# A change to a kernel

A Trainium2 kernel in raw Bass. Each change is traced through the code before it is run; then its result is given, and at the end why.

## The inputs

From the reference program:

~~~python
D_MODEL = 1024
BATCH = 1
SEQ = 512
DEPTH = 2
DEC_BATCH = 8
DEC_SEQ = 8
PAST_LEN = 4096
PAGE_SIZE = 128
N_MIXERS = 2
N_HGRN_LAYERS = (DEPTH + 1) // 2
N_S5_LAYERS = DEPTH // 2
HGRN_HEAD_DIM = 128
HGRN_HEADS = D_MODEL // HGRN_HEAD_DIM
HGRN_CHUNK = 32
S5_GROUP_CH = 16
S5_GROUPS = D_MODEL // S5_GROUP_CH
S5_STATE = 64
S5_DT_MIN = 1e-3
S5_DT_MAX = 1e-1
D_FF = 2816
MACARON_SCALE = 0.5
EPS = 1e-6
GATE_FLOOR = 1e-30
kernel_name = "hgrn2_s5_macaron_hybrid_step"
_drawn_inputs = setup_inputs
def setup_inputs(seed: int = 0) -> dict:
    key = jax.random.key(seed)
    ks = iter(jax.random.split(key, 32))
    f32 = jnp.float32
    def nrm(shape, scale):
        return jax.random.normal(next(ks), shape, f32) * scale
    def gain(shape):
        return 1.0 + nrm(shape, 0.02)
    D, F = D_MODEL, D_FF
    G, GC, P = S5_GROUPS, S5_GROUP_CH, S5_STATE
    H, K = HGRN_HEADS, HGRN_HEAD_DIM
    NA, NB = N_HGRN_LAYERS, N_S5_LAYERS
    return {
        "x_prompt": nrm((BATCH, SEQ, D), 1.0),
        "x_sample": nrm((DEC_BATCH, DEC_SEQ, D), 1.0),
        "state_hgrn": nrm((NA, DEC_BATCH, H, K, K), 0.3),
        "state_s5_re": nrm((NB, DEC_BATCH, G, P), 0.1),
        "state_s5_im": nrm((NB, DEC_BATCH, G, P), 0.1),
        "ln_ffn1": gain((DEPTH, D)),
        "ffn1_w_in": nrm((DEPTH, D, 2 * F), D ** -0.5),
        "ffn1_w_out": nrm((DEPTH, F, D), F ** -0.5),
        "ln_mix": gain((DEPTH, D)),
        "ln_ffn2": gain((DEPTH, D)),
        "ffn2_w_in": nrm((DEPTH, D, 2 * F), D ** -0.5),
        "ffn2_w_out": nrm((DEPTH, F, D), F ** -0.5),
        "hgrn_lb_logits": nrm((DEPTH, D), 0.1),
        "hgrn_w_in": nrm((NA, D, 4 * D), D ** -0.5),
        "hgrn_gnorm": gain((NA, K)),
        "hgrn_w_out": nrm((NA, D, D), D ** -0.5),
        "s5_a_re": -0.5 + nrm((NB, G, P), 0.01),
        "s5_a_im": jnp.pi * jnp.arange(P, dtype=f32) + nrm((NB, G, P), 0.01),
        "s5_log_dt": jax.random.uniform(next(ks), (NB, G), f32, math.log(S5_DT_MIN), math.log(S5_DT_MAX)),
        "s5_b_re": nrm((NB, G, P, GC), (2 * GC) ** -0.5),
        "s5_b_im": nrm((NB, G, P, GC), (2 * GC) ** -0.5),
        "s5_c_re": nrm((NB, G, GC, P), (2 * P) ** -0.5),
        "s5_c_im": nrm((NB, G, GC, P), (2 * P) ** -0.5),
        "s5_d": nrm((NB, D), 1.0),
        "s5_w_glu": nrm((NB, D, 2 * D), D ** -0.5),
        "ln_final": gain((D,)),
    }
def setup_inputs(seed=0):
    import zlib
    import numpy as np
    out = dict(_drawn_inputs(seed))
    spreads = {}
    factors = {'ln_ffn1': 3.681,
     'ln_ffn2': 5.747,
     'hgrn_gnorm': 15.982,
     's5_a_re': 16.727,
     's5_c_re': 24.504,
     's5_c_im': 24.648,
     'ln_final': 7.822}
    for name, (base, spread) in spreads.items():
        noise = np.random.default_rng([zlib.crc32(name.encode()), seed]).standard_normal(out[name].shape)
        drawn = base * np.exp(spread * noise) if base else spread * noise
        out[name] = __import__('jax').numpy.asarray(drawn.astype(out[name].dtype))
    for name, factor in factors.items():
        out[name] = (out[name] * factor).astype(out[name].dtype)
    return out
~~~

## The kernel

This version passes the check below. Parts that the changes do not touch are left out, as marked.

~~~python
from contextlib import ExitStack
import concourse.bass as bass
from concourse import mybir
F32 = mybir.dt.float32
F32R = mybir.dt.float32r
I32 = mybir.dt.int32
U8 = mybir.dt.uint8
ALU = mybir.AluOpType
ACT = mybir.ActivationFunctionType
D_MODEL = 1024
SEQ = 512
DEC_BATCH = 8
DEC_SEQ = 8
D_FF = 2816
HEADS = 8
# ... lines 16 to 22 left out
T = SEQ + SAMPLE
# ... lines 24 to 26 left out
NK = D_MODEL // P
# ... lines 28 to 42 left out
class Phase:
    def __init__(self, kind, name, pairs, kt, cols, at):
        self.kind, self.name, self.pairs, self.kt, self.cols = kind, name, pairs, kt, cols
# ... lines 46 to 49 left out
    def last_use(self, j):
        end = self.tile0 + self.pairs * self.cols
        return (int(self.kind != "glu"), end - 1 + j) if self.cols == 2 else (j, end)
def phases():
    at = {"pair": 0, "tile": 0}
# ... lines 55 to 60 left out
    out.append(Phase("hgrn_in", ("hgrn", 0), HEADS, NK, 2, at))
    out.append(Phase("hgrn_out", ("hgrn", 0), NK // 2, NK, 1, at))
# ... lines 63 to 81 left out
def build_trunk(nc, x_prompt, x_sample, state_hgrn, state_s5_re, state_s5_im, ln_ffn1, ffn1_w_in, ffn1_w_out,
# ... lines 83 to 85 left out
    PH, END = phases()
# ... lines 87 to 100 left out
    h_hi = sb("h_hi", [P, NK, T], F32R)
    h_lo = sb("h_lo", [P, NK, T], F32R)
# ... lines 103 to 150 left out
    o_hi = sb("o_hi", [P, NK, T], F32R)
    o_lo = sb("o_lo", [P, NK, T], F32R)
# ... lines 153 to 157 left out
    v_pad = sb("v_t", [P, T_PAD])
    v_t = v_pad[:, 0:T]
    pre = sb("pre", [P, T])
# ... lines 161 to 194 left out
    def stacked(ct):
        half, c = divmod(ct, NK // 2)
        at = half * ST // 2 + (c % 2) * G_CT
# ... lines 198 to 213 left out
    with ctx:
# ... lines 215 to 268 left out
        vt_full = sem("vt_full")
# ... lines 270 to 286 left out
        o_ready = sem("o_ready")
# ... lines 288 to 322 left out
        up_at, at = {}, 0
        for p in PH:
            if p.kind == "up":
# ... lines 326 to 331 left out
        MAKES = {("down", ("ffn1_0", 1)): 1, ("hgrn_out", ("hgrn", 0)): 2, ("down", ("ffn2_0", 1)): 3,
# ... lines 333 to 350 left out
        def _(sp):
# ... lines 352 to 360 left out
            def w_source(ph, j, i):
                kind, (name, g) = ph.kind, ph.name
                if kind in ("up", "down"):
# ... lines 364 to 366 left out
                if kind == "up":
                    v = w_in[layer].rearrange("(k p) (a f c) -> p k a f c", p=P, a=2, c=P)
                    return [v[:, :, a, i * 2 + (f0 + j), :] for a in range(2)]
                if kind == "down":
                    v = w_out[layer, f0 * P:(f0 + ph.kt) * P].rearrange("(k p) (m c) -> p k m c", p=P, c=P)
                    return [v[:, :, i * 2 + j, :]]
                if kind == "hgrn_in":
                    v = hgrn_w_in[0].rearrange("(k p) (r h c) -> p k r h c", p=P, r=4, c=P)
                    return [v[:, :, 2 * j + a, i, :] for a in range(2)]
                if kind == "hgrn_out":
# ... lines 377 to 379 left out
            def load_pair(ph, i):
                for j in range(2):
# ... lines 382 to 388 left out
                    else:
                        for r in range(2):
                            k0, k1 = r * ph.kt // 2, (r + 1) * ph.kt // 2
                            sp.dma_start(dst[:, 0, k0:k1], src[0][:, k0:k1]).then_inc(w_dma[j], 16)
# ... lines 393 to 430 left out
            for ph in PH:
                makes_s5 = ph.kind == "down" and ph.name[0] == "ffn1_0"
                if ph.kind == "hgrn_in":
# ... lines 434 to 439 left out
                    with sp.Fori(1, HEADS // 2) as i:
# ... lines 441 to 446 left out
                elif makes_s5:
# ... lines 448 to 451 left out
                elif ph.kind == "glu":
# ... lines 453 to 475 left out
                    with sp.Fori(1, ph.pairs) as i:
                        load_pair(ph, i)
                elif ph.kind == "up" and ph.name[0] == "ffn2_0":
                    with sp.Fori(0, NK // 2) as i:
                        load_pair(ph, i)
                        spread_taps(i + ph.name[1] * (NK // 2))
                    with sp.Fori(NK // 2, ph.pairs) as i:
                        load_pair(ph, i)
                else:
                    if ph is PH[0]:
                        load_pair(ph, 0)
                    with sp.Fori(int(ph is PH[0]), ph.pairs) as i:
                        load_pair(ph, i)
                    if ph.kind == "hgrn_out":
                        for h in (HEADS - 2, HEADS - 1):
# ... lines 491 to 502 left out
            for b in range(2):
                sp.wait_ge(s_st[b], 32 * HEADS // 2 + 1)
# ... lines 505 to 524 left out
        def _(act):
# ... lines 526 to 532 left out
            def split(ph, j, i, prev, i_prev):
                if prev is not None:
                    if i_prev is None:
                        s, n = prev.last_use(j)
                        act.wait_ge(full[s], n)
                    elif prev.kind == "glu":
                        for s in range(2):
                            act.wait_ge(full[s], i_prev * 2 + (prev.tile0 + j + 1))
                    elif prev.cols == 2:
                        act.wait_ge(full[1], i_prev * 2 + (prev.tile0 + j + 1))
                    else:
                        act.wait_ge(full[j], i_prev + (prev.tile0 + 1))
                act.wait_ge(w_dma[j], i * 32 + (ph.pair0 * 32 + 32))
                nc.scalar.activation(w_hi[j][:, 0:ph.size], w_raw[j][:, 0:ph.size], ACT.Copy).then_inc(w_hi_done[j], 1)
            def split_next(n, ph, j, i, last):
                if j == 0:
                    if isinstance(i, int) and i == 0:
                        if n and ph.kind != "hgrn_out":
                            split(ph, 1, 0, PH[n - 1], None)
                    else:
                        split(ph, 1, i, ph, i - 1)
                elif not last:
                    split(ph, 0, i + 1, ph, i)
                elif n + 1 < len(PH) and (ph.kind, ph.name) not in MAKES:
                    split(PH[n + 1], 0, 0, ph, None)
            def split_ahead(n, ph, j, last):
                if last and j == 0 and n + 1 < len(PH) and (ph.kind, ph.name) in MAKES:
                    split(PH[n + 1], 0, 0, ph, None)
            def norm_tile(r, m, taken):
# ... lines 562 to 568 left out
                elif fill is not None:
                    nc.scalar.activation(cols(h_hi, m), cols(x, m), ACT.Copy, scale=vec[:, bass.ds(m + gain, 1)])\
# ... lines 571 to 579 left out
            for m in range(NK):
                if m == 2:
                    split(PH[0], 0, 0, None, None)
                if m == 5:
                    split(PH[0], 1, 0, None, None)
                norm_tile(0, m, (x_read, m + 1))
            def ffn_up(n, ph):
                base = up_at[ph.name]
                def unit(i, j, last=False):
                    u = i * 2 + (base + j)
                    t = i * 2 + (ph.tile0 + j)
                    split_next(n, ph, j, i, last)
                    if ph.name[1] == 0 and j == 0 and isinstance(i, int) and i == 0:
                        root(READS[(ph.kind, ph.name)])
                    act.wait_ge(free[0], t + 1)
                    act.wait_ge(g_full, u)
                    nc.scalar.activation(t_s[:], t_a[:], ACT.Silu).then_inc(silu_done, 1)
                    act.wait_ge(g_full, u + 1)
                    act.wait_ge(begun, 1)
                    nc.scalar.activation(cols(g_hi, i * 2 + j), t_g[:], ACT.Copy).then_inc(g_hi_done, 1)
                for j in range(2):
                    unit(0, j)
                with act.Fori(1, ph.pairs - 1) as i:
                    for j in range(2):
                        unit(i, j)
                for j in range(2):
                    unit(ph.pairs - 1, j, last=True)
            def ffn_down(n, ph):
# ... lines 608 to 614 stand in the diff
                            act.wait_ge(ct_full, ct + 1)
                            act.wait_ge(cpart_done, ct)
                            v = ps[:, 7, 0:2 * P].rearrange("p (q g c) -> p q g c", g=2, c=GROUP_CH)
                            o = c_t[:].rearrange("p r s c -> p (r s) c")
                            nc.scalar.activation(o[0:STATE], v[0:STATE, :, 0], ACT.Copy)
                            nc.scalar.activation(o[STATE:P], v[STATE:P, :, 1], ACT.Copy).then_inc(ct_done, 1)
                            act.wait_ge(bl_full, ct + 1)
                            act.wait_ge(wb_st_done, ct * 16)
                            for q in range(2):
                                ins = nc.scalar.activation(wb_st[:, q].rearrange("p s q -> p (s q)"), ps[:, 4 + q, :],
                                                           ACT.Copy)
                            ins.then_inc(wbst_done, 1)
                            act.wait_ge(wbst_done, ct + 1)
                            act.wait_ge(begun, 1)
                            act.dma_start(wb_d[ct], wb_st[:]).then_inc(wb_st_done, 16)
                        else:
                            act.wait_ge(cpart_done, ct + 1)
                            act.wait_ge(begun, 1)
                            act.dma_start(wc_d[ct].rearrange("p r s q -> p (r s) q"),
                                          c_pow[:, :, :, GROUP_CH:].rearrange("p r s q -> p (r s) q"))\
                               .then_inc(wc_st_done, 16)
                    split_ahead(n, ph, j, last)
# ... lines 637 to 650 left out
                with act.Fori(1, ph.pairs - 1) as i:
                    for j in range(2):
                        unit(i, j)
                for j in range(2):
                    unit(ph.pairs - 1, j, last=True)
            def hgrn(n_ph, ph):
                def project_f(n, b):
                    act.wait_ge(free[1], n * 2 + (ph.tile0 + 1))
                    nc.scalar.activation(k_t[b][:], pre[:], ACT.Sigmoid, scale=-1.0).then_inc(sig_done, 1)
                    if not isinstance(n, int) or n:
                        act.wait_ge(qk_done, n * LEVELS - (LEVELS - 2))
                    nc.scalar.activation(f_t[:], pre[:], ACT.Sigmoid).then_inc(sig_done, 1)
                def project_g(n, b):
                    act.wait_ge(free[1], n * 2 + (ph.tile0 + 2))
                    nc.scalar.activation(s_g[b][:], pre[:], ACT.Silu).then_inc(silu_g, 1)
                def take_turned(m, bank_done, dst, done):
                    act.wait_ge(bank_done, m + 1)
                    if not isinstance(m, int) or m:
# ... lines 669 to 671 left out
                def own_values(m):
                    act.wait_ge(vtok_done, m + 1)
                    if not isinstance(m, int) or m:
# ... lines 675 to 686 left out
                    ins.then_inc(decay_done, 1)
                def squares(m):
                    act.wait_ge(o_full, m + 1)
                    if not isinstance(m, int) or m:
                        act.wait_ge(og_done, m)
                    nc.scalar.activation(sq[:, 0:SEQ], ps[:, 5, :], ACT.Square)
                    nc.scalar.activation(sq[:, SEQ:T], ps[:, 4, 0:SAMPLE], ACT.Square).then_inc(osq_done, 1)
                def head_root(head):
                    act.wait_ge(r_full, head + 1)
                    nc.scalar.activation(halves(sq[:]), ps[:, 6:8, 0:HALF], ACT.Sqrt, scale=1.0 / P, bias=eps_t[:])\
                        .then_inc(osd_done, 1)
                def o_high(head):
                    if head is not None:
                        act.wait_ge(og_done, head + 1)
                        act.wait_ge(begun, 1)
                        nc.scalar.activation(cols(o_hi, head), ssq[:], ACT.Copy).then_inc(o_hi_done, 1)
                def step(n, b, m, turn, before, last=False):
                    if n is not None:
                        if isinstance(n, int) and n == 0:
                            split(ph, 1, 0, PH[n_ph - 1], None)
                            root(READS[(ph.kind, ph.name)])
                        else:
                            split(ph, 1, n, ph, n - 1)
                    elif m is not None:
# ... lines 711 to 716 stand in the diff
                        act.wait_ge(wb_st_done, 16 * NK)
                        act.wait_ge(wc_st_done, 16 * NK)
                        act.wait_ge(kz_st_done, 32 * NK)
                        take_turned(m, vt_full, v_tok, vtok_done)
                    if n is not None:
                        if last:
                            split(PH[n_ph + 1], 0, 0, ph, None)
                        else:
                            split(ph, 0, n + 1, ph, n)
                    if m is not None:
                        own_values(m)
# ... lines 728 to 734 stand in the diff
                step(0, 0, None, None, None)
                step(1, 1, 0, 0, None)
                with act.Fori(0, HEADS // 2 - 2) as i:
                    step(i * 2 + 2, 0, i * 2 + 1, i, i * 2)
                    step(i * 2 + 3, 1, i * 2 + 2, i + 1, i * 2 + 1)
                step(HEADS - 2, 0, HEADS - 3, HEADS // 2 - 2, HEADS - 4)
                step(HEADS - 1, 1, HEADS - 2, HEADS // 2 - 1, HEADS - 3, last=True)
                step(None, 0, HEADS - 1, HEADS // 2 - 1, HEADS - 2)
                step(None, 0, None, None, HEADS - 1)
            def s5(n, ph):
                root(4)
                act.wait_ge(sin_full, 1)
                for q in range(2):
                    v = ps[:, 6, 2 * P * q:2 * P * (q + 1)].rearrange("p (b s) -> p b s", s=ST)
                    ins = nc.scalar.activation(s5_s[:, q, :, PROMPT_BLOCKS:].rearrange("p s b -> p b s"), v, ACT.Copy)
                ins.then_inc(sin_done, 1)
                def take_v(ct):
                    act.wait_ge(v_full, ct + 1)
                    b = 4 + 2 * (ct % 2)
                    o = s5_v[:, :, ST_CT * ct:ST_CT * (ct + 1), :].rearrange("p r s n -> p r (s n)")
                    nc.scalar.activation(o, ps[:, b:b + 2, 0:HALF], ACT.Copy).then_inc(v_read, 1)
                for at in range(NK + 2):
# ... lines 757 to 821 left out
                def unit(i, j, last=False):
                    split_next(n, ph, j, i, last)
# ... lines 824 to 827 left out
                    split_ahead(n, ph, j, last)
# ... lines 829 to 831 left out
                with act.Fori(1, ph.pairs - 1) as i:
                    for j in range(2):
                        unit(i, j)
                for j in range(2):
                    unit(ph.pairs - 1, j, last=True)
            for n, ph in enumerate(PH):
                {"up": ffn_up, "down": ffn_down, "hgrn_in": hgrn, "hgrn_out": ffn_down, "glu": s5}[ph.kind](n, ph)
# ... lines 839 to 849 left out
        def _(dve):
            link = Chain(dve, dve_link)
            V = nc.vector
            def norm_tile(r, m):
                gain, fill = NORMS[r]
                if fill is not None:
                    dve.wait_ge(h_hi_done, m + (fill * NK + 1))
                    V.scalar_tensor_tensor(out=cols(h_lo, m), in0=cols(x, m), scalar=vec[:, bass.ds(m + gain, 1)],
                                           in1=f32(cols(h_hi, m)), op0=ALU.mult, op1=ALU.subtract).then_inc(h_ready, 1)
# ... lines 859 to 861 left out
            def rest(ph, j, i):
                dve.wait_ge(w_hi_done[j], i + (ph.pair0 + 1))
                n = ph.size
                V.tensor_tensor(w_lo[j][:, 0:n], w_raw[j][:, 0:n], f32(w_hi[j][:, 0:n]), ALU.subtract)\
                    .then_inc(w_ready[j], 1)
            def rest_next(n, ph, j, i, last):
                if j == 0:
                    if not (isinstance(i, int) and i == 0) or ph.kind != "hgrn_out" and n:
                        rest(ph, 1, i)
                elif not last:
                    rest(ph, 0, i + 1)
                elif n + 1 < len(PH):
                    rest(PH[n + 1], 0, 0)
# ... lines 875 to 886 left out
            for m in range(NK + 1):
# ... lines 888 to 894 left out
                if m == 3:
                    rest(PH[0], 0, 0)
                if m == 6:
                    rest(PH[0], 1, 0)
# ... lines 899 to 1066 left out
            def ffn_up(n, ph):
                base = up_at[ph.name]
                if (ph.kind, ph.name) in READS:
                    reciprocal(READS[(ph.kind, ph.name)])
                def unit(i, j, last=False):
                    u = i * 2 + (base + j)
                    t = i * 2 + (ph.tile0 + j)
                    rest_next(n, ph, j, i, last)
# ... lines 1075 to 1086 left out
                if ph is PH[0]:
# ... lines 1088 to 1091 left out
                    bounds()
                    unit(1, 1)
                    step_sizes()
                    unit(2, 0)
                    lambda_bar()
                    unit(2, 1)
                    b_factor()
                    unit(3, 0)
                    powers()
                    unit(3, 1)
                    first = 4
                with dve.Fori(first, ph.pairs - 1) as i:
                    for j in range(2):
                        unit(i, j)
                for j in range(2):
                    unit(ph.pairs - 1, j, last=True)
            def down(n, ph):
                r = MAKES.get((ph.kind, ph.name))
                pieces = ph.kind == "down" and ph.name[0] == "ffn1_0"
                if r is not None:
                    if ph.kind == "hgrn_out":
                        dve.wait_ge(o_ready, HEADS)
# ... lines 1114 to 1120 stand in the diff
                    m = i * 2 + j
                    dve.wait_ge(full[j], i + (ph.tile0 + 1))
                    V.scalar_tensor_tensor(out=halves(cols(x, m)), in0=pair(j), scalar=scale, in1=halves(cols(x, m)),
                                           op0=ALU.mult, op1=ALU.add).then_inc(free[j], 1)
                    if r is not None:
                        norm_tile(r, m)
                link.settle()
                at, per = link.base, 6 + 2 + 5 + 5 if pieces else 0
                if pieces:
                    for j in range(2):
                        unit(0, j)
                    assert link.n == per
                    link.n = 0
                if not pieces:
                    for j in range(2):
                        unit(0, j)
                with dve.Fori(1, ph.pairs - 1) as i:
                    link.base = i * per + at
                    for j in range(2):
                        unit(i, j)
                    assert link.n == per
                    link.n = 0
                link.base = (ph.pairs - 1) * per + at
                for j in range(2):
                    unit(ph.pairs - 1, j, last=True)
# ... lines 1146 to 1148 left out
            def hgrn(n_ph, ph):
# ... lines 1150 to 1153 left out
                def level(m, b, n):
                    dve.wait_ge(sc_full, m * LEVELS + (n + 1))
                    q, k = q_t[b], k_t[b]
                    if n == 0:
                        V.tensor_tensor(q[:], q[:], f_t[:], ALU.mult).then_inc(qk_done, 1)
                    else:
                        if n == 3 and (not isinstance(m, int) or m):
                            dve.wait_ge(decay_done, m)
                        half = HALVINGS[n - 1]
                        span = T if half < DEC_SEQ else SEQ
                        blocks = span // (2 * half)
                        at = {1: None, 2: 0, 4: 288, 8: 432, 16: 504, 32: 536, 64: 552, 128: 560}
                        e = f_t[:, 0:span] if half == 1 else e_t[:, at[half]:at[half] + span // half]
                        e = e.rearrange("p (n h) -> p n h", h=2)
                        out = e_t[:, at[2 * half]:at[2 * half] + blocks]
                        qv = q[:, 0:span].rearrange("p (n h l) -> p n h l", h=2, l=half)
                        kv = k[:, 0:span].rearrange("p (n h l) -> p n h l", h=2, l=half)
                        shape = [P, blocks, half]
                        dve.wait_ge(qk_done, m * LEVELS + n)
                        V.tensor_tensor(qv[:, :, 1], qv[:, :, 1], e[:, :, 0:1].to_broadcast(shape), ALU.mult)
                        V.tensor_tensor(kv[:, :, 0], kv[:, :, 0], e[:, :, 1:2].to_broadcast(shape), ALU.mult)
                        V.tensor_tensor(out, e[:, :, 0], e[:, :, 1], ALU.mult).then_inc(qk_done, 1)
                    dve.wait_ge(begun, 1)
                    if n == 0 and (not isinstance(m, int) or m):
                        dve.wait_ge(o_full, m)
                    dve.wait_ge(sc_read, m * LEVELS + n)
                    shape = [P, CHUNKS, P]
                    ins = V.copy_predicated(score[:, 0:SEQ].rearrange("p (c q) -> p c q", q=P),
                                            masks[:, n, :].unsqueeze(1).to_broadcast(shape),
                                            ps[:, 4 + n % 2, :].rearrange("p (c q) -> p c q", q=P))
                    if n < SAMPLE_LEVELS:
                        ins = V.copy_predicated(score[0:SAMPLE, SEQ:T], masks_s[:, n, :],
                                                ps[0:SAMPLE, 6 + n % 2, 0:SAMPLE])
                    ins.then_inc(sc_read, 1)
                def take(dst, s, n, k):
                    dve.wait_ge(full[s], n * 2 + (ph.tile0 + k + 1))
                    scaled(dst, s).then_inc(free[s], 1)
                def gates(n, b):
                    dve.wait_ge(sig_done, n * 2 + 2)
                    link(V.tensor_scalar(f_t[:], f_t[:], lb_c[:, bass.ds(n, 1)], lb[:, bass.ds(n, 1)], ALU.mult, ALU.add))
                    V.tensor_scalar(f_t[:], f_t[:], GATE_FLOOR, None, ALU.max)
                    V.tensor_scalar(k_t[b][:], k_t[b][:], lb_c[:, bass.ds(n, 1)], None, ALU.mult).then_inc(gates_done, 1)
# ... lines 1196 to 1209 left out
                def tail(m, b):
# ... lines 1211 to 1215 left out
                    dve.wait_ge(o_ready, m)
# ... lines 1217 to 1222 left out
                def invert(head, quarter):
                    if head is not None:
                        dve.wait_ge(osd_done, head + 1)
                        at = slice(quarter * T // 4, (quarter + 1) * T // 4)
                        V.reciprocal(o_rs[:, at], sq[:, at]).then_inc(inv_done, 1)
                def normalise(head):
                    if head is not None:
                        dve.wait_ge(on_done, head + 1)
                        dve.wait_ge(inv_done, head * 4 + 4)
                        V.tensor_tensor(ssq[:], ssq[:], o_rs[:], ALU.mult).then_inc(og_done, 1)
                def o_rest(head):
                    if head is not None:
                        dve.wait_ge(o_hi_done, head + 1)
                        V.tensor_tensor(cols(o_lo, head), ssq[:], f32(cols(o_hi, head)), ALU.subtract).then_inc(o_ready, 1)
                def step(n, b, m, turn, before, last=False):
                    links = int(n is not None) + (CHUNKS - 1 if m is not None else 0)
                    mb = 1 - b
                    if m is not None:
                        level(m, mb, 0)
                        level(m, mb, 1)
                    if n is not None:
# ... lines 1244 to 1251 stand in the diff
                    if n is not None:
# ... lines 1253 to 1260 stand in the diff
                        gates(n, b)
                    if m is not None:
                        level(m, mb, 6)
                    if n is not None:
                        if not isinstance(n, int) or n:
                            dve.wait_ge(vt_full, n)
                        take(v_t[:], 0, n, 1)
                        invert(before, 1)
                        if last:
                            rest(PH[n_ph + 1], 0, 0)
                        else:
                            rest(ph, 0, n + 1)
                    if m is not None:
                        level(m, mb, 7)
                    if n is None:
                        invert(before, 1)
                    invert(before, 2)
                    invert(before, 3)
                    normalise(before)
# ... lines 1280 to 1286 stand in the diff
                    assert link.n == links, (link.n, links)
                link.settle()
                step(0, 0, None, None, None)
                link.settle()
                step(1, 1, 0, 0, None)
                link.settle()
                at = link.base
                one = 1 + CHUNKS - 1
                with dve.Fori(0, HEADS // 2 - 2) as i:
                    link.base = i * (2 * one) + at
                    step(i * 2 + 2, 0, i * 2 + 1, i, i * 2)
                    link.settle()
                    step(i * 2 + 3, 1, i * 2 + 2, i + 1, i * 2 + 1)
                    link.n = 0
                link.base = at + (HEADS // 2 - 2) * 2 * one
                step(HEADS - 2, 0, HEADS - 3, HEADS // 2 - 2, HEADS - 4)
                link.settle()
                step(HEADS - 1, 1, HEADS - 2, HEADS // 2 - 1, HEADS - 3, last=True)
                link.settle()
                step(None, 0, HEADS - 1, HEADS // 2 - 1, HEADS - 2)
                link.settle()
                step(None, 0, None, None, HEADS - 1)
            def s5(n, ph):
# ... lines 1310 to 1383 left out
                def unit(i, j, last=False):
                    t = i * 2 + (ph.tile0 + j)
                    m = i * 2 + j
                    rest_next(n, ph, j, i, last)
# ... lines 1388 to 1395 left out
                with dve.Fori(1, ph.pairs - 1) as i:
                    for j in range(2):
                        unit(i, j)
                for j in range(2):
                    unit(ph.pairs - 1, j, last=True)
            for n, ph in enumerate(PH):
                {"up": ffn_up, "down": down, "hgrn_in": hgrn, "hgrn_out": down, "glu": s5}[ph.kind](n, ph)
# ... lines 1403 to 1412 left out
        def _(pe):
# ... lines 1414 to 1416 left out
            def sum_tokens(r):
# ... lines 1418 to 1421 left out
                if r == 2:
                    pe.wait_ge(og_done, HEADS)
# ... lines 1424 to 1428 left out
            def product(ph, j, a, i, hi, lo, before=None, part=None):
                k0, k1 = part or (0, ph.kt)
                s, t = (a, i * 2 + (ph.tile0 + j)) if ph.cols == 2 else (j, i + ph.tile0)
                if k0 == 0:
                    pe.wait_ge(w_ready[j], i + (ph.pair0 + 1))
                    pe.wait_ge(free[s], t)
                for k in range(k0, k1):
                    if before is not None:
                        before(k)
                    at = (a * ph.kt + k) * P
                    for n, (w, v) in enumerate(((w_hi, hi), (w_hi, lo), (w_lo, hi))):
                        for h in range(2):
                            ins = M.matmul(ps[:, 2 * s + h, 0:HALF], w[j][:, at:at + P], v[:, k, h * HALF:(h + 1) * HALF],
                                           start=k == 0 and n == 0, stop=k == ph.kt - 1 and n == 2)
                if k1 == ph.kt:
                    ins.then_inc(full[s], 1)
# ... lines 1445 to 1458 left out
            for m in range(NK):
                if m < 2:
                    tokens(NK - 2 + m)
                for a in range(2):
                    product(PH[0], 0, a, 0, h_hi, h_lo, lambda k: pe.wait_ge(h_ready, k + 1), (m, m + 1))
# ... lines 1464 to 1468 left out
            def reads_norm(ph):
                r = READS[(ph.kind, ph.name)]
# ... lines 1471 to 1476 left out
            def ffn_up(ph):
                first = reads_norm(ph) if (ph.kind, ph.name) in READS else None
                for j in range(int(ph is PH[0]), 2):
                    for a in range(2):
                        product(ph, j, a, 0, h_hi, h_lo, first if (j, a) == (0, 0) else None)
                with pe.Fori(1, ph.pairs) as i:
                    for j in range(2):
                        for a in range(2):
                            product(ph, j, a, i, h_hi, h_lo)
# ... lines 1486 to 1506 left out
            def down(ph):
                pieces = ph.name[0] == "ffn1_0"
                made = up_at.get(ph.name, 0)
                def before(k):
                    if ph.kind == "hgrn_out":
                        pe.wait_ge(o_ready, k + 1)
                    elif k == 0:
                        pe.wait_ge(g_ready, made + ph.kt - 1)
                    elif k == ph.kt - 1:
                        pe.wait_ge(g_ready, made + ph.kt)
                hi, lo = (o_hi, o_lo) if ph.kind == "hgrn_out" else (g_hi, g_lo)
                ct0 = ph.name[1] * (NK // 2)
                def pair_of(i, first=None):
# ... lines 1520 to 1522 left out
                    if first is not None and ph.kind == "hgrn_out":
                        begun_at = HEADS - 2
                        product(ph, 0, 0, i, hi, lo, first, (begun_at, HEADS - 1))
                        product(ph, 1, 0, i, hi, lo, None, (begun_at, HEADS - 1))
                        product(ph, 0, 0, i, hi, lo, first, (HEADS - 1, HEADS))
                    else:
                        product(ph, 0, 0, i, hi, lo, first)
                    if pieces:
                        b_turned(i + ct0)
                    product(ph, 1, 0, i, hi, lo, None, (HEADS - 1, HEADS) if begun_at else None)
# ... lines 1533 to 1537 left out
                with pe.Fori(1, ph.pairs) as i:
                    pair_of(i)
            def hgrn(ph):
                def level(m, b, n):
                    if n == 0:
                        if not isinstance(m, int) or m:
                            pe.wait_ge(on_done, m)
                            pe.wait_ge(s_out_done, m)
                        pe.wait_ge(gates_done, m + 1)
                    else:
                        pe.wait_ge(qk_done, m * LEVELS + n)
                    if n >= 2:
                        pe.wait_ge(sc_read, m * LEVELS + (n - 1))
                    for c in range(CHUNKS):
                        at = slice(c * P, (c + 1) * P)
                        ins = M.matmul(ps[:, 4 + n % 2, at], k_t[b][:, at], q_t[b][:, at], start=True, stop=True)
                    if n < SAMPLE_LEVELS:
                        ins = M.matmul(ps[:, 6 + n % 2, 0:SAMPLE], k_pad[b][:, SEQ:T_PAD], q_t[b][:, SEQ:T],
                                       start=True, stop=True)
                    ins.then_inc(sc_full, 1)
# ... lines 1558 to 1561 left out
                def v_turned(m):
                    pe.wait_ge(free[0], m * 2 + (ph.tile0 + 2))
                    pe.wait_ge(sc_read, m * LEVELS + SAMPLE_LEVELS)
                    if not isinstance(m, int) or m:
                        pe.wait_ge(osd_done, m)
                    turned(v_pad, vt_full)
# ... lines 1568 to 1579 left out
                    for h in range(2):
                        v = v_seq[:, 4 * h:4 * h + 4, :].rearrange("p b v -> p (b v)")
                        ins = M.matmul(ps[:, 6 + h, :], k_tok[:, CHUNKS, :], v, start=True, stop=True)
                    ins.then_inc(kvs_full, 1)
                def tail(m, b):
                    pe.wait_ge(sc_read, m * LEVELS + LEVELS)
                    pe.wait_ge(chain_done, m + 1)
                    for c in range(CHUNKS):
                        at = slice(c * P, (c + 1) * P)
                        M.matmul(ps[:, 5, at], v_tok[:, c, :], score[:, at], start=True, stop=c == 0)
                        if c:
                            M.matmul(ps[:, 5, at], s_chunk[:, c - 1, :], q_t[b][:, at], start=False, stop=True)
                    pe.wait_ge(decay_done, m + 1)
                    M.matmul(ps[:, 4, 0:SAMPLE], v_tok[:, CHUNKS, :], score[:, SEQ:T], start=True, stop=False)
                    for n in range(DEC_BATCH):
                        at = SEQ + n * DEC_SEQ
                        ins = M.matmul(ps[:, 4, n * DEC_SEQ:(n + 1) * DEC_SEQ], s_in[b][:, n, :],
                                       q_t[b][:, at:at + DEC_SEQ], start=False, stop=n == DEC_BATCH - 1)
                    ins.then_inc(o_full, 1)
                def sums(count):
                    pe.wait_ge(osq_done, count)
                    pe.wait_ge(s_out_done, count)
# ... lines 1602 to 1610 stand in the diff
                            tile, k0 = divmod(done, NK)
# ... lines 1612 to 1620 stand in the diff
                            if at == SAMPLE_LEVELS and (not isinstance(m, int) or m):
                                pe.wait_ge(sc_read, m * LEVELS + SAMPLE_LEVELS)
                                sums(m)
                            if at == SAMPLE_LEVELS + 1:
                                v_turned(m)
                            if at == LEVELS:
                                k_turned(m, 1 - b)
                            if at == LEVELS + 1:
                                chunk_adds(m)
                                sampled_adds(m)
                    if m is not None:
                        tail(m, 1 - b)
                out_ph = PH[PH.index(ph) + 1]
                pe.wait_ge(wbst_done, NK)
# ... lines 1635 to 1645 stand in the diff
                for q in range(2):
                    for h in range(2):
                        at = (2 * q + h) * P
                        ins = turn(ps[:, 6, at:at + P], st_rows[:, q, h])
                ins.then_inc(sin_full, 1)
                pe.wait_ge(sd_done, 5)
                def blocks_first(ct):
                    pe.wait_ge(u_done, ct + 1)
                    if ct:
                        pe.wait_ge(t1_read, ct)
                    for t in range(LIFT):
                        ins = turn(ps[0:BLOCKS, t // 4, (t % 4) * P:(t % 4 + 1) * P], u_t[:, ct, t * BLOCKS:(t + 1) * BLOCKS])
                    ins.then_inc(t1_full, 1)
                def places_first(ct):
                    pe.wait_ge(t1_read, ct + 1)
                    if ct:
                        pe.wait_ge(t2_read, ct)
                    for g in range(G_CT):
                        ins = turn(ps[:, 2 + g // 4, (g % 4) * BLOCKS:(g % 4 + 1) * BLOCKS],
                                   turned[ct % 2][:, g * P:(g + 1) * P], BLOCKS)
                    ins.then_inc(t2_full, 1)
                def block_adds(ct):
# ... lines 1668 to 1721 left out
                def glu_part(k0, k1):
                    if k0 == 0:
                        pe.wait_ge(f_done, 2)
                    product(ph, 0, 0, 0, z_hi, z_lo, lambda k: pe.wait_ge(z_ready, k + 1), (k0, k1))
# ... lines 1726 to 1746 left out
                product(ph, 0, 1, 0, z_hi, z_lo)
                for a in (1, 0):
                    product(ph, 1, a, 0, z_hi, z_lo)
                with pe.Fori(1, ph.pairs) as i:
                    for j in range(2):
                        for a in (1, 0):
                            product(ph, j, a, i, z_hi, z_lo)
            for ph in PH:
                {"up": ffn_up, "down": down, "hgrn_in": hgrn, "hgrn_out": down, "glu": s5}[ph.kind](ph)
# ... lines 1756 to 1775 left out
_OUTS = [(1, SEQ, D_MODEL), (DEC_BATCH, DEC_SEQ, D_MODEL), (1, 1, HEADS, P, P), (1, 1, GROUPS, STATE),
         (1, 1, GROUPS, STATE), (1, DEC_BATCH, HEADS, P, P), (1, DEC_BATCH, GROUPS, STATE),
         (1, DEC_BATCH, GROUPS, STATE)]
def kernel(**inputs):
# ... lines 1780 to 1785 left out
    for name in _INS:
        a = _np.ascontiguousarray(inputs[name])
        arrays[f"in_{name}_dram"] = a
        args.append(nc.dram_tensor(f"in_{name}_dram", a.shape, _mybir.dt.from_np(a.dtype), kind="ExternalInput").ap())
    for i, shape in enumerate(_OUTS):
        args.append(nc.dram_tensor(f"out_{i}_dram", shape, F32, kind="ExternalOutput").ap())
# ... lines 1792 to 1794 left out
~~~

## The check

Each version is built for the chip and then run in the instruction-level simulator with its race detector on. The run must end, and the outputs must be finite and agree with the reference within bounds. A version can fail by a data race, a semaphore race, a deadlock, NaN or inf, wrong values, a read of memory that it has not written, or a refusal by the build. The simulator fills memory that was never written with NaN and refuses most reads of bytes that still belong to an earlier tile.

## Change 1, to the kernel above

~~~diff
--- before.py
+++ after.py
@@ -608,7 +608,11 @@
                 r = MAKES.get((ph.kind, ph.name))
                 pieces = ph.kind == "down" and ph.name[0] == "ffn1_0"
                 def unit(i, j, last=False):
-                    split_next(n, ph, j, i, last)
+                    at_once = ph.kind == "hgrn_out" and isinstance(i, int) and i == 0
+                    if at_once and j == 0:
+                        split(ph, 0, 1, ph, 0)
+                    if not at_once:
+                        split_next(n, ph, j, i, last)
                     if pieces:
                         ct = i + ph.name[1] * (NK // 2)
                         if j == 0:
@@ -711,6 +715,8 @@
                         split(PH[n_ph + 1], 1, 0, ph, None)
                     if n is not None:
                         project_f(n, b)
+                    elif m is not None:
+                        project_g(HEADS - 1, 1)
                     if before is not None:
                         head_root(before)
                     if m is not None:
@@ -728,7 +734,7 @@
                         decayed(m, 1 - b, turn)
                         take_turned(m, kt_full, k_tok, ktok_done)
                     o_high(before)
-                    if n is not None:
+                    if n is not None and not last:
                         project_g(n, b)
                     if m is not None:
                         squares(m)
@@ -1114,7 +1120,11 @@
                     clear_ssq(r)
                 scale = 1.0 if ph.kind == "hgrn_out" else 0.5
                 def unit(i, j, last=False):
-                    rest_next(n, ph, j, i, last)
+                    at_once = ph.kind == "hgrn_out" and isinstance(i, int) and i == 0
+                    if at_once and j == 0:
+                        rest(ph, 0, 1)
+                    if not at_once:
+                        rest_next(n, ph, j, i, last)
                     if pieces and j == 0:
                         b_part(i + ph.name[1] * (NK // 2))
                         c_part(i + ph.name[1] * (NK // 2))
@@ -1244,8 +1254,6 @@
                         take(q_t[b][:], 0, n, 0)
                     if n is not None:
                         rest(ph, 1, n)
-                    elif m is not None:
-                        rest(PH[n_ph + 1], 1, 0)
                     if m is not None:
                         level(m, mb, 2)
                         level(m, mb, 3)
@@ -1253,8 +1261,12 @@
                         if not isinstance(n, int) or n:
                             dve.wait_ge(silu_g, n)
                         take(pre[:], 1, n, 0)
+                    elif m is not None:
+                        take(pre[:], 1, HEADS - 1, 1)
                     if m is not None:
                         level(m, mb, 4)
+                        if n is None:
+                            rest(PH[n_ph + 1], 1, 0)
                         level(m, mb, 5)
                     invert(before, 0)
                     if n is not None:
@@ -1280,7 +1292,7 @@
                     if m is not None:
                         chain(m, mb, turn)
                     o_rest(before)
-                    if n is not None:
+                    if n is not None and not last:
                         take(pre[:], 1, n, 1)
                     if m is not None:
                         tail(m, mb)
@@ -1602,9 +1614,13 @@
                     for h in range(2):
                         ins = M.matmul(ps[:, 6 + h, 0:HALF], ones[:], sq[:, h * HALF:(h + 1) * HALF], start=True, stop=True)
                     ins.then_inc(r_full, 1)
-                def step(n, b, m):
+                def out_part(j, k0, k1):
+                    product(out_ph, j, 0, 0, o_hi, o_lo, lambda k: pe.wait_ge(o_ready, k + 1), (k0, k1))
+                def step(n, b, m, last=False):
                     first = reads_norm(ph) if isinstance(n, int) and n == 0 else None
                     cuts = (3, 6, 9, 13, 16, 19, 22, 25, 28, 30, 32)
+                    if n is not None and last:
+                        cuts = (2, 4, 7, 10, 12, 14, 16, 18, 20, 22, 24)
                     done = 0
                     for at, cut in enumerate(cuts):
                         while n is not None and done < cut:
@@ -1612,9 +1628,10 @@
                             k1 = min(NK, k0 + cut - done)
                             product(ph, tile // 2, tile % 2, n, h_hi, h_lo, first if tile == 0 else None, (k0, k1))
                             done += k1 - k0
-                        if n is None and at < HEADS - 2:
-                            j, k = divmod(2 * at, HEADS - 2)
-                            product(out_ph, j, 0, 0, o_hi, o_lo, lambda k: pe.wait_ge(o_ready, k + 1), (k, k + 2))
+                        if n is None and at < NK // 2:
+                            product(ph, 1, 1, HEADS - 1, h_hi, h_lo, None, (2 * at, 2 * at + 2))
+                        if n is None and at >= NK // 2:
+                            out_part(*((0, 0, 2), (0, 2, 4), (0, 4, 5), (0, 5, 6), (1, 0, 1), (1, 1, 2), (1, 2, 3))[at - 4])
                         if m is not None:
                             if at < LEVELS:
                                 level(m, 1 - b, at)
@@ -1635,11 +1652,15 @@
                 pe.wait_ge(kz_done, NK)
                 step(0, 0, None)
                 step(1, 1, 0)
-                with pe.Fori(0, HEADS // 2 - 1) as i:
+                with pe.Fori(0, HEADS // 2 - 2) as i:
                     step(i * 2 + 2, 0, i * 2 + 1)
                     step(i * 2 + 3, 1, i * 2 + 2)
+                step(HEADS - 2, 0, HEADS - 3)
+                step(HEADS - 1, 1, HEADS - 2, last=True)
                 step(None, 0, HEADS - 1)
+                out_part(1, 3, 4)
                 sums(HEADS)
+                out_part(1, 4, HEADS - 2)
             def s5(ph):
                 sum_tokens(4)
                 pe.wait_ge(rows_ld, 32)
~~~

### Trace

1. The hunks in order:
   - ACT `ffn_down`: for `hgrn_out` pair 0, `split(ph, 0, 1, ph, 0)` moves from unit (0,1) to unit (0,0). It touches `w_hi[0]`, `w_hi_done[0]`, `full[0]`.
   - ACT hgrn `step`: `project_g(HEADS - 1, 1)` goes into the step with `n` None and leaves the `last` step (`pre`, `s_g[1]`, `free[1]`, `silu_g`).
   - DVE `down`: `rest(ph, 0, 1)` moves in the same way (`w_lo[0]`, `w_ready[0]`).
   - DVE hgrn `step`: `rest(PH[n_ph + 1], 1, 0)` moves to between levels 4 and 5. `take(pre[:], 1, HEADS - 1, 1)` moves to after level 3 of the drain step.
   - PE `step`: new `out_part`, and a new `cuts` for `last` that ends at 24. Tile 3 of head 7 goes into the drain step (banks 2, 3), and the output product starts at `at` = 4.
   - PE driver: the Fori is shortened to 2 trips, with steps 6 and 7 written out and `out_part` calls around `sums(HEADS)`.

2. Units of the `hgrn_out` hunks. Old ACT unit (0,0) did nothing for `hgrn_out`, and unit (0,1) split (0,1). The new unit (0,0) does the split and unit (0,1) does nothing, so the count on `w_hi_done[0]` is the same. The split waits `full[0] >= tile0 + 1`, which PE raises when output tile 0 has finished k = 7, so `w_hi[0]` is not overwritten early. DVE `rest(ph, 0, 1)` waits `w_hi_done[0]`, and PE's product needs nothing later from either engine. There is no cycle in this place.

3. Does the deferred tile 3 of head 7 collide in `pre`? DVE `take(pre[:], 1, 7, 0)` is followed by ACT's two sigmoids. `gates(7, 1)` on DVE waits `sig_done >= 16`, so the later overwrite of `pre` in the drain step is after both reads. ACT `project_g(7, 1)` waits `free[1] >= tile0 + 16`, which that take raises. These lines close it.

4. Is `w_hi[1]` replaced before the deferred tile has used it? `split(PH[n_ph + 1], 1, 0, ph, None)` waits `full[1] >= end`, with `end = tile0 + 16`. That count comes only when PE finishes (j=1, a=1) of head 7, at `at` = 3 of the drain step. The order holds.

5. The drain step by hand, m = 7:
   - PE at 0 to 3 runs parts (0,2), (2,4), (4,6), (6,8) with levels 0 to 3 between them in banks 4 to 7.
   - The product wants `free[1] >= tile0 + 15`, given by the take of f in step 7.
   - DVE takes tile 3 after level 3, giving `free[1] = tile0 + 16`. `out_part(1, 0, 1)` at 8 needs exactly that.
   - `out_part(0, 0, 2)` at 4 needs `w_ready[0]`, raised in step 7 with `last=True`.
   - ACT's `head_root(6)` waits `r_full` from `sums(7)` at 4. PE's `v_turned(7)` at 5 waits `osd_done >= 7`. ACT reaches it after a split and a `project_g` whose needs are both met by then.

   The drain step has no loop of waits. Parts of j = 0 cover k 0..6 and j = 1 covers 0..3, then 3..4 and 4..6, which agrees with `begun_at = HEADS - 2`.

6. The new `cuts` in step 7 (n = 7, m = 6). The units are k slices, 8 a tile. The tiles are q (0..8, slot 0), f (8..16, slot 1) and v (16..24, slot 0). With `cuts = (2, 4, 7, 10, 12, 14, 16, 18, 20, 22, 24)`:
   - at 0: done 2; at 1: 4; at 2: 7; at 3: 10, so q is complete at 3.
   - at 4: 12; at 5: 14; at 6: 16, so f is complete only at 6.
   - at 10: 24, so v is complete there.

   The old cuts gave 9 at 2 and 16 at 4, so f was complete at 4.

7. Does the later q tile stall DVE? DVE does levels 0 and 1, then `take(q_t[b][:], 0, n, 0)`. PE at 2 runs level 2, which waits `qk_done >= 6*8 + 2`, given by DVE level 1. PE at 3 issues its product first and completes q, then level 3, which waits `qk_done >= 51` from DVE level 2. DVE gets past the q take before that, so this shift alone is harmless.

8. Does the later f tile stall DVE? The DVE order in step 7 is levels 2 and 3, then
   `take(pre[:], 1, n, 0)`, then `level(m, mb, 4)` and `level(m, mb, 5)`.
   The take waits `full[1] >= 7*2 + tile0 + 1 = tile0 + 15`. Two increments a head over heads 0 to 6 leave `full[1]` at tile0 + 14, so only the f tile of head 7 can meet it, when `k1 == ph.kt`, at `at` = 6.

9. PE on its way to `at` = 6:
   - at 4: product to 12, then level 4 waits `qk_done >= 52`. DVE level 3 raises the fourth count of head 6, so it is met. `sums(6)` waits `sc_read >= 52`, also given by level 3.
   - at 5: product to 14, then `level(6, 0, 5)` takes the `else` branch: `pe.wait_ge(qk_done, m * LEVELS + n)` = 48 + 5 = 53.

   The 53rd increment is in DVE `level(6, 0, 4)`: each level issues one, `.then_inc(qk_done, 1)`. LEVELS is 8: level 0 and the seven halvings up to 64. That level stands after the f take.

10. Could another line free either side? PE's f slices 14..16 stand in its program at `at` = 6, after the wait at 5. DVE's level 4 stands after its wait for `full[1]`. Within one engine the wait holds back what follows; the Trainium skill describes each engine as having its own instruction stream, synchronised with others only by semaphores. The printed increments of `qk_done` are in DVE `level` alone, and those of `full` in PE `product`. In `hgrn` ACT only waits, for `full`, `free` or `qk_done`. The question ends in a closed cycle: PE waits for 53 on `qk_done`, DVE for tile0 + 15 on `full[1]`.

11. Cross-check with steady steps: 16 at index 4 puts f's last slice before level 4, so DVE's take is satisfied before PE needs 5 counts of `qk_done`. Thus the passing version does not have this cycle, and steps 0 to 6 keep its cuts. The driver split is right too: 2 Fori trips cover n = 2..5, then 6 and 7.

12. Weighing: buffers and banks in the moved pieces are ordered on the printed lines. The cuts of the last head put the f tile two slots too late, and the cycle is the same on every schedule. The forecast is a deadlock in step 7, before the drain step is reached.

Verdict before the run: it deadlocks (chance of passing: 3 in 100).

### Result

The version deadlocked.

~~~text
DeadlockException: Deadlock detected!
simulate(): machine quiescent with 10 timeline(s) still parked — deadlock:
  Core 0: DVE waits for PE, PE waits for DVE.
  The program has branches, so an instruction said to be still to come may never run.
  Core 0: DVE is stuck at I-5853 (TensorTensor, kernel.py:891): full1 (Sem116) is 44 and must be >= 45. PE I-10875 (Matmult, kernel.py:1453) would add 1, but comes 22 instructions after I-10851, where PE is stuck; 43 more instructions would add to it.
  Core 0: PE is stuck at I-10851 (EventSemaphore, just before kernel.py:1565): qk_done (Sem158) is 52 and must be >= 53. DVE I-5858 (TensorTensor, kernel.py:1185) would add 1, but comes 4 instructions after I-5853, where DVE is stuck; 11 more instructions would add to it.
  Core 0: PL is stuck at I-16642 (EventSemaphore, just after kernel.py:522): barrier_Pool_Activation_PE_DVE_SP_gather (Sem96) is 0 and must be >= 4. ACT I-16633 (Drain, just after kernel.py:853) would add 1, but comes 765 instructions after I-2399, where ACT is stuck; 3 more instructions would add to it.
  Core 0: SP is stuck at I-519 (EventSemaphore, just before kernel.py:
~~~

## Trying a fix

Steps 8 to 10 found it: DVE's `full1` 44 of 45 is their f take, PE's `qk_done` 52 of 53 their level 5. The repair needs 16 by `at` 5. Likely `k_turned` at 8 needs DVE level 7, behind the v take, so 24 must come earlier too.

~~~diff
--- before.py
+++ after.py
@@ -1621,5 +1621,5 @@
                     cuts = (3, 6, 9, 13, 16, 19, 22, 25, 28, 30, 32)
                     if n is not None and last:
-                        cuts = (2, 4, 7, 10, 12, 14, 16, 18, 20, 22, 24)
+                        cuts = (3, 6, 9, 13, 16, 19, 22, 24, 24, 24, 24)
                     done = 0
                     for at, cut in enumerate(cuts):
~~~

The f tile now ends at index 4 and v at 7, the same indices as in the steady steps, so DVE's takes stand behind products that PE reaches first. The total stays 24, and repeated cuts issue nothing. Tile 3 remains in the drain step with its four parts. The remaining risk is a fault in the drain step, never reached before; its printed waits for `pre`, the weights and `o_ready` appear to close. Chance of passing: 88 in 100.

The patched version passed the check.

The pass confirms that f complete at index 4 and v at 7 remove the deadlock, and that the drain step and the early `out_part` calls run to the end; it was not run on a chip. The patch cures the fault. It gives up the even spread: indices 8 to 10 get no slices of head 7. That v had to end earlier rests on the left-out `k_turned` and was not tested alone.

## Why change 1 failed

Each tile's last slice must stand in PE's program before the first PE wait whose increment DVE issues only after taking that tile. The order comes from the printed waits. Before the change, f ended at index 4, before PE's level 4. With in-order engine streams synchronised only through semaphores, as the Trainium skill describes, a chip would hang too (not run).

The trace in hindsight. The forecast was right. Steps 8 and 9 decided it: they give the same two waits as the message. Step 12 is false in "the f tile two slots too late": two is the shift from the old index 4. At index 5 PE issues its product before level 5, so finishing f there would still break this cycle; index 6 is one slot past the last safe one.

The trace missed a companion cycle through ACT: `project_f` waits for the f take through `free[1]` and stands before `head_root(5)`, while PE's `v_turned(6)` at index 5 waits for that root through `osd_done` >= 6. With f at index 6, moving DVE's levels alone would not have been enough; the patched version ends f at index 4 and so removes both. Step 6 put the end of v at index 10 and no later step tested it against PE's waits. The failing run never reached step 5's drain step; the passing run of the patched version went through it.

To carry over. When slices of a product are spread more thinly between other work, find for each tile the index at which it completes, and compare it with every wait that PE passes earlier, on DVE and on ACT: the increments awaited there must stand before those engines' waits for that tile.
